# A change to a kernel

A Trainium2 kernel in raw Bass. Each change is traced through the code before it is run; then its result is given, and at the end why.

## The inputs

From the reference program:

~~~python
D_MODEL = 1024
BATCH = 1
SEQ = 1024
DEPTH = 2
DEC_BATCH = 8
DEC_SEQ = 8
PAST_LEN = 4096
PAGE_SIZE = 128
N_MIXERS = 2
N_ATT_LAYERS = (DEPTH + 1) // 2
N_SG_LAYERS = DEPTH // 2
HEAD_DIM = 128
N_HEADS = D_MODEL // HEAD_DIM
N_KV_HEADS = 2
GROUP = N_HEADS // N_KV_HEADS
IDX_HEADS = 4
IDX_DIM = 64
IDX_SCALE = (IDX_DIM ** -0.5) * (IDX_HEADS ** -0.5)
TOPK_MAX = 256
Q_BLOCK = 64
CHUNK = 128
SG_WIDTH = D_MODEL
SG_GROUPS = 8
SG_GROUP_DIM = SG_WIDTH // SG_GROUPS
D_FF = -(-8 * D_MODEL // (3 * 256)) * 256
ATT_SIZES = (N_HEADS * HEAD_DIM, N_KV_HEADS * HEAD_DIM, N_KV_HEADS * HEAD_DIM,
             IDX_HEADS * IDX_DIM, IDX_DIM, IDX_HEADS)
ATT_IN = sum(ATT_SIZES)
ATT_SPLITS = tuple(int(c) for c in np.cumsum(ATT_SIZES)[:-1])
EPS = 1e-6
kernel_name = "dsa_gmlp_hybrid_decode_step"
_drawn_inputs = setup_inputs
def setup_inputs(seed: int = 0) -> dict:
    key = jax.random.key(seed)
    ks = jax.random.split(key, 24)
    n_pages = PAST_LEN // PAGE_SIZE
    n_used = DEC_BATCH * n_pages
    n_pool = n_used + n_used // 4
    f32 = jnp.float32
    def nrm(k, shape, scale=1.0):
        return jax.random.normal(k, shape, f32) * scale
    perm = jax.random.permutation(ks[0], n_pool)
    page_table = perm[:n_used].reshape(DEC_BATCH, n_pages).astype(jnp.int32)
    return {
        "x_prompt": nrm(ks[1], (BATCH, SEQ, D_MODEL)),
        "x_sample": nrm(ks[2], (DEC_BATCH, DEC_SEQ, D_MODEL)),
        "cache_k": nrm(ks[3], (N_ATT_LAYERS, n_pool, PAGE_SIZE, N_KV_HEADS, HEAD_DIM)),
        "cache_v": nrm(ks[4], (N_ATT_LAYERS, n_pool, PAGE_SIZE, N_KV_HEADS, HEAD_DIM)),
        "cache_kidx": nrm(ks[5], (N_ATT_LAYERS, n_pool, PAGE_SIZE, IDX_DIM)),
        "page_table": page_table,
        "norm_mix": 1.0 + nrm(ks[6], (DEPTH, D_MODEL), 0.02),
        "norm_ffn": 1.0 + nrm(ks[7], (DEPTH, D_MODEL), 0.02),
        "att_w_in": nrm(ks[8], (N_ATT_LAYERS, D_MODEL, ATT_IN), D_MODEL ** -0.5),
        "att_q_norm": 1.0 + nrm(ks[9], (N_ATT_LAYERS, HEAD_DIM), 0.02),
        "att_k_norm": 1.0 + nrm(ks[10], (N_ATT_LAYERS, HEAD_DIM), 0.02),
        "att_w_out": nrm(ks[11], (N_ATT_LAYERS, N_HEADS * HEAD_DIM, D_MODEL), (N_HEADS * HEAD_DIM) ** -0.5),
        "sg_w_in": nrm(ks[12], (N_SG_LAYERS, D_MODEL, 2 * SG_WIDTH), D_MODEL ** -0.5),
        "sg_v_norm": 1.0 + nrm(ks[13], (N_SG_LAYERS, SG_WIDTH), 0.02),
        "sg_w_s": nrm(ks[14], (N_SG_LAYERS, SG_GROUPS, CHUNK, CHUNK), CHUNK ** -0.5),
        "sg_b_s": 1.0 + nrm(ks[15], (N_SG_LAYERS, SG_GROUPS, CHUNK), 0.1),
        "sg_w_out": nrm(ks[16], (N_SG_LAYERS, SG_WIDTH, D_MODEL), SG_WIDTH ** -0.5),
        "ffn_w_gu": nrm(ks[17], (DEPTH, D_MODEL, 2 * D_FF), D_MODEL ** -0.5),
        "ffn_w_down": nrm(ks[18], (DEPTH, D_FF, D_MODEL), D_FF ** -0.5),
    }
def setup_inputs(seed=0):
    import zlib
    import numpy as np
    out = dict(_drawn_inputs(seed))
    spreads = {}
    factors = {'norm_ffn': 2.799, 'att_q_norm': 8.0, 'sg_v_norm': 7.514, 'sg_b_s': 3.913}
    for name, (base, spread) in spreads.items():
        noise = np.random.default_rng([zlib.crc32(name.encode()), seed]).standard_normal(out[name].shape)
        drawn = base * np.exp(spread * noise) if base else spread * noise
        out[name] = __import__('jax').numpy.asarray(drawn.astype(out[name].dtype))
    for name, factor in factors.items():
        out[name] = (out[name] * factor).astype(out[name].dtype)
    return out
~~~

## The kernel

This version passes the check below. Parts that the changes do not touch are left out, as marked.

~~~python
from contextlib import ExitStack
import numpy as np
import concourse.bass as bass
from concourse import mybir
F32 = mybir.dt.float32
F32R = mybir.dt.float32r
BF16 = mybir.dt.bfloat16
I32 = mybir.dt.int32
ALU = mybir.AluOpType
ACT = mybir.ActivationFunctionType
AX = mybir.AxisListType
P = 128
D = 1024
# ... lines 14 to 81 left out
    def at(self, S, name, shape, dtype, slot, more=0):
# ... lines 83 to 91 left out
    def __init__(self, S, sums, columns, width, name="", like=None, out=None):
# ... lines 93 to 145 left out
    def __init__(self, S, x, gain, width, g, tmp, hi, lo, rows=None):
# ... lines 147 to 219 left out
HALF = KH * P
# ... lines 221 to 246 left out
def ffn_operands(S, arena, ahead, later=True):
# ... lines 248 to 299 left out
        before, own, _ = self.steps[j]
# ... lines 301 to 332 left out
        before, own, made = self.steps[j]
# ... lines 334 to 449 left out
def ffn_stage(nc, name, W, own, xT, x_saved, last_saved, a_kept, o_kept, gain, early_sums, arena, ahead, w_gu, w_down, g, nxt=None, coming=None):
# ... lines 451 to 453 left out
    LAST = FT - 1
# ... lines 455 to 460 left out
    with Scope(nc, name) as S:
        ops = ffn_operands(S, arena, ahead)
        wh, wl = (arena.at(S, n, [P, 3, HALF], F32R, 14, 12 * HALF * i) for i, n in enumerate(("w_hi_more", "w_lo_more")))
        E, rows, both, g0 = (arena.at(S, n, [P, w], F32, 14, 24 * HALF + more) for n, w, more in (
# ... lines 465 to 481 left out
        A11, A12, A21, A22 = W.raw[:, 0, 0:HALF], W.raw[:, 0, HALF:D], W.raw[:, 1, 0:HALF], W.raw[:, 1, HALF:D]
# ... lines 483 to 504 left out
        A_S1, A_S2, A_1, A_S3, A_S4, A_22 = range(1, 7)
        FIRST = {A_S1: 1, A_S2: 2, A_1: 0, A_22: 3, A_S3: 4, A_S4: 5}
        w_count = lambda n, what: (FIRST, SECOND)[n][what] if isinstance(n, int) and n < 2 else 6 * n + (what - 1)
        SECOND = {A_1: 6, A_S1: 7, A_S2: 8, A_S3: 9, A_S4: 10, A_22: 11}
        NEEDS = (A_1, A_S1, A_S2, A_1, A_S3, A_S4, A_22)
# ... lines 510 to 531 left out
        def sums_of(z):
            if z < OUTS:
                return E[:, 0:2 * P], E[:, 2 * P:4 * P], more_sums[:, H2:H2 + 2 * P]
            return E[:, 0:3 * P], more_sums[:, 0:3 * P], more_sums[:, 3 * P:6 * P]
# ... lines 536 to 557 left out
        def _(sp):
            def load_set(n):
                sp.wait_ge(w_lo_ready, w_count(n - 1, A_S4))
# ... lines 561 to 584 left out
            def load_raw0(z):
# ... lines 586 to 588 left out
                else:
                    sp.wait_ge(w_lo_ready, w_count(LAST, A_S4))
# ... lines 591 to 716 left out
        def _(act):
# ... lines 718 to 728 left out
            def high_s1(n, free):
                w_high(n, 2, E[:, :], w_sums, sum_count(n, SUM_1), free)
            def high_s2(n, free):
                w_high(n, 3, E[:, :], w_sums, sum_count(n, SUM_2), free)
# ... lines 733 to 736 left out
            def high_s3(n, free):
                w_high(n, 4, A21, w_sums, sum_count(n, SUM_3), free)
            def high_s4(n, free):
                w_high(n, 5, A12, w_sums, sum_count(n, SUM_4), free)
# ... lines 741 to 753 left out
            def prepare(n, at):
                high_s1(n + 1, at + 2)
                high_s2(n + 1, at + 3)
                high_1(n + 1, at + 4)
                silu(n, g0[:, :], g0_ready, s0_ready)
                high_s3(n + 1, at + 5)
                high_s4(n + 1, at + 6)
                silu(n, g1, g1_ready, s1_ready)
# ... lines 762 to 811 left out
            def one_set(n, keeping=()):
# ... lines 813 to 820 left out
                prepare(n, PRODUCTS * n)
# ... lines 822 to 922 left out
        def _(dve):
# ... lines 924 to 941 left out
            def w_low(n, i, what, source):
                dve.wait_ge(w_hi_ready, w_count(n, what))
                h, l = w_parts(i)
                nc.vector.tensor_tensor(l, source, h.bitcast(F32), ALU.subtract).then_inc(w_lo_ready, 1)
            def low_1(n):
                dve.wait_ge(w_hi_ready, w_count(n, A_1))
                nc.vector.tensor_tensor(W.lo[:, 0, :], W.raw[:, 0, :], W.hi[:, 0, :].bitcast(F32),
                                        ALU.subtract).then_inc(w_lo_ready, 1)
            def sum_1(n):
                if isinstance(n, int) and n == 0:
                    dve.wait_ge(own.loaded[1], 16)
                else:
                    dve.wait_ge(w_loaded[1], 16 * n)
                nc.vector.tensor_tensor(E[:, :], A21, A22, ALU.add).then_inc(w_sums, 1)
            def sum_3(n):
                if isinstance(n, int) and n == 0:
                    dve.wait_ge(own.loaded[0], 16)
                else:
                    dve.wait_ge(w_loaded[0], 16 * n)
                nc.vector.tensor_tensor(A21, A11, A21, ALU.subtract).then_inc(w_sums, 1)
            def sum_2(n):
                dve.wait_ge(w_lo_ready, w_count(n, A_S1))
                nc.vector.tensor_tensor(E[:, :], E[:, :], A11, ALU.subtract).then_inc(w_sums, 1)
            def sum_4(n):
                dve.wait_ge(w_lo_ready, w_count(n, A_S2 if isinstance(n, int) and n < 2 else A_1))
                nc.vector.tensor_tensor(A12, A12, E[:, :], ALU.subtract).then_inc(w_sums, 1)
            def combine(out, a, b, at, done):
                dve.wait_ge(products, at)
                nc.vector.tensor_tensor(two(out), pair(b), two(a), ALU.add).then_inc(done, 1)
            def make_u2(n):
                dve.wait_ge(t_ready, n + 1)
                combine(u2, t, 2, PRODUCTS * n + 3, u2_ready)
            def make_u4(n):
                dve.wait_ge(u2_ready, n + 1)
                combine(u4[:, :], u2, 1, PRODUCTS * n + 3, u4_ready)
            def make_g0(n):
                dve.wait_ge(products, PRODUCTS * n + 4)
                nc.vector.tensor_tensor(two(g0[:, :]), pair(0), two(rows[:, 0:H2]), ALU.mult).then_inc(g0_ready, 1)
            def make_c22(n):
                dve.wait_ge(u4_ready, n + 1)
                combine(c22, u4[:, :], 3, PRODUCTS * n + 5, c22_ready)
            def make_g1(n):
                combine(g1, u4[:, :], 2, PRODUCTS * n + 6, c12_ready)
                dve.wait_ge(c12_ready, n + 1)
                nc.vector.tensor_tensor(g1, g1, rows[:, H2:TOK], ALU.mult).then_inc(g1_ready, 1)
            def scale_s0(n):
                dve.wait_ge(s0_ready, n + 1)
                nc.vector.tensor_tensor(g0[:, :], g0[:, :], rows[:, 0:H2], ALU.mult).then_inc(s0_scaled, 1)
            def finish(n, left, right, free):
                dve.wait_ge(s1_ready, n + 1)
                nc.vector.tensor_tensor(g1, g1, rows[:, H2:TOK], ALU.mult).then_inc(s1_scaled, 1)
                combine(c21, u2, 3, PRODUCTS * n + 7, c21_ready)
                dve.wait_ge(s1_scaled, n + 1)
                for sem, count in free:
                    dve.wait_ge(sem, count)
                nc.vector.tensor_tensor(right, g1, c22, ALU.mult).then_inc(act_ready, 1)
                dve.wait_ge(s0_scaled, n + 1)
                dve.wait_ge(c21_ready, n + 1)
                nc.vector.tensor_tensor(left, g0[:, :], c21, ALU.mult).then_inc(act_ready, 1)
            def finish_first(m):
                free = () if isinstance(m, int) and m == 0 else (
                    (kept_lo, kept_count(m - 1, T3)), (kept_sums, kept_sum(m - 1, T4)))
                finish(2 * m, a0, a1, free)
            def finish_second(m):
                free = () if isinstance(m, int) and m == 0 else ((kept_lo, kept_count(m - 1, T4)),)
                finish(2 * m + 1, b21, b22, free)
            def finish_flat(n):
                finish(n, a0, a1, ((act_stored, 32 * (n - FLAT)),))
            def keep_low(m, i):
                dve.wait_ge(kept_hi, kept_count(m, i))
                j = STAGE_OF[i][0]
                nc.vector.tensor_tensor(stage_lo[j], raw_block[i], stage_hi[j].bitcast(F32), ALU.subtract).then_inc(kept_lo, 1)
            def keep_sum(out, a, b, waits):
                for sem, count in waits:
                    dve.wait_ge(sem, count)
                nc.vector.tensor_tensor(out, a, b, ALU.subtract).then_inc(kept_sums, 1)
            def first_low(m):
                keep_low(m, B11)
                keep_sum(a0, a1, a0, ((kept_lo, kept_count(m, B11)),))
                keep_low(m, T1)
            def more_low(m):
                keep_sum(a0, b22, a0, ((act_ready, 4 * m + 4), (kept_lo, kept_count(m, T1))))
                keep_sum(a1, b22, a1, ((kept_sums, kept_sum(m, T1)),))
                keep_low(m, B21)
                keep_sum(b21, b21, a0, ((kept_sums, kept_sum(m, T2)), (kept_lo, kept_count(m, B21))))
                keep_low(m, T2)
                keep_low(m, T3)
# ... lines 1029 to 1034 stand in the diff
                sum_3(n + 1)
                sum_2(n + 1)
                make_u2(n)
                make_u4(n)
                w_low(n + 1, 3, A_S2, E[:, :])
                make_g0(n)
                low_1(n + 1)
                sum_4(n + 1)
                make_c22(n)
                w_low(n + 1, 4, A_S3, A21)
                make_g1(n)
                scale_s0(n)
                w_low(n + 1, 5, A_S4, A12)
            sum_1(0)
            w_low(0, 2, A_S1, E[:, :])
            sum_3(0)
            sum_2(0)
            take(T2)
            w_low(0, 3, A_S2, E[:, :])
            low(T2, KH - 1)
            low(B21, KH - 1)
            w_low(0, 6, A_22, A22)
            dve.wait_ge(summed, 1)
            nc.vector.tensor_tensor(sums_in[:, :], bank(6)[:, 0:NTT], early_sums[:, :], ALU.add).then_inc(mean_in, 1)
            dve.wait_ge(mean_in, 1)
            R.begin(nc, dve)
            take(T3)
            take(T4)
            w_low(0, 4, A_S3, A21)
            sum_4(0)
            R.rest(nc, dve)
            for k in range(KH - 1):
                low(T3, k)
            w_low(0, 5, A_S4, A12)
            low(T3, KH - 1)
            make_u2(0)
            make_u4(0)
            for k in range(KH):
                low(B22, k)
            dve.wait_ge(rows_ready, 3)
            make_g0(0)
            sum_1(1)
            low(T4, 0)
            low(T4, 1)
            make_c22(0)
            low(T4, 2)
            low(T4, 3)
            low_1(1)
            w_low(1, 2, A_S1, E[:, :])
            sum_3(1)
            sum_2(1)
            w_low(1, 3, A_S2, E[:, :])
            make_g1(0)
            sum_4(1)
            w_low(1, 4, A_S3, A21)
            scale_s0(0)
            w_low(1, 5, A_S4, A12)
# ... lines 1092 to 1098 stand in the diff
            prepare(2)
            finish_first(1)
            w_low(3, 6, A_22, A22)
            last_low(0)
            first_low(1)
            prepare(3)
            with dve.Fori(2, FOLDED) as r:
                finish_second(r - 1)
                w_low(2 * r, 6, A_22, A22)
                more_low(r - 1)
                prepare(2 * r)
                finish_first(r)
                w_low(2 * r + 1, 6, A_22, A22)
                last_low(r - 1)
                first_low(r)
                prepare(2 * r + 1)
            finish_second(FOLDED - 1)
            w_low(FLAT, 6, A_22, A22)
            more_low(FOLDED - 1)
            prepare(FLAT)
            finish_first(FOLDED)
            w_low(FLAT + 1, 6, A_22, A22)
            last_low(FOLDED - 1)
            prepare(FLAT + 1)
            with dve.Fori(FLAT + 2, LAST) as r:
                finish_flat(r - 1)
                w_low(r, 6, A_22, A22)
                prepare(r)
            finish_flat(LAST - 1)
            w_low(LAST, 6, A_22, A22)
            def d_sum1(z):
                dve.wait_ge(*lower_loaded(z))
                if z:
                    dve.wait_ge(d_lo_ready, d_count(z - 1, D_S1))
                else:
                    dve.wait_ge(w_lo_ready, w_count(LAST, A_S2))
                    dve.wait_ge(w_sums, sum_count(LAST, SUM_4))
                nc.vector.tensor_tensor(sums_of(z)[0], lower(z)[0], lower(z)[1], ALU.add).then_inc(d_sums, 1)
            def d_sum3(z):
                dve.wait_ge(d_loaded[0], 32 * (z + 1))
                dve.wait_ge(d_sums, d_sum(z, DSUM_1))
                nc.vector.tensor_tensor(lower(z)[0], A11[:, 0:columns(z)], lower(z)[0], ALU.subtract).then_inc(d_sums, 1)
            def d_sum2(z):
                dve.wait_ge(d_sums, d_sum(z, DSUM_1))
                if z:
                    dve.wait_ge(d_lo_ready, d_count(z - 1, D_S2))
                    dve.wait_ge(d_sums, d_sum(z - 1, DSUM_4))
                nc.vector.tensor_tensor(sums_of(z)[1], sums_of(z)[0], A11[:, 0:columns(z)], ALU.subtract).then_inc(d_sums, 1)
            def d_sum4(z):
                dve.wait_ge(d_sums, d_sum(z, DSUM_2))
                if z:
                    dve.wait_ge(d_lo_ready, d_count(z - 1, D_S4))
                nc.vector.tensor_tensor(sums_of(z)[2], A12[:, 0:columns(z)], sums_of(z)[1], ALU.subtract).then_inc(d_sums, 1)
            def d_low(z, what):
                w = columns(z)
                dve.wait_ge(d_hi_ready, d_count(z, what))
                if what == D_1:
                    nc.vector.tensor_tensor(two_of(W.lo[:, 0, :], w), two_of(W.raw[:, 0, :], w),
                                            two_of(W.hi[:, 0, :], w).bitcast(F32), ALU.subtract).then_inc(d_lo_ready, 1)
                    return
                i, source = {D_S2: (T2, sums_of(z)[1]), D_S3: (T3, lower(z)[0]), D_S1: (T1, sums_of(z)[0]), D_22: (T4, lower(z)[1]),
                             D_S4: (B22, sums_of(z)[2])}[what]
                h, l = w_parts(SLOT[i])
                nc.vector.tensor_tensor(l[:, 0:w], source, h[:, 0:w].bitcast(F32), ALU.subtract).then_inc(d_lo_ready, 1)
            def d_add(z, n):
                dve.wait_ge(d_products, PRODUCTS * z + n + 1)
                before = BEFORE[n]
                dve.wait_ge(*read_of(z if before < n else z - OUTS, before))
                if OUTS <= z < 2 * OUTS and n == 6:
                    dve.wait_ge(back_added, 2 * (z - OUTS) + 1)
                elif z >= 2 * OUTS:
                    dve.wait_ge(back_added, 2 * OUTS)
                out = target(z, n)
                nc.vector.tensor_tensor(two(out), pair(bank_of(z, n)), two(out), ALU.add).then_inc(d_added, 1)
            def add_back(z, h):
                dve.wait_ge(x_back, 32 * (z - OUTS + 1))
                dve.wait_ge(*read_of(z - OUTS, 6))
                dve.wait_ge(*read_of(z, 3 if h == 0 else 5))
                out = xT[:, sets[z][1] + KH * h, :]
                nc.vector.tensor_tensor(out, out, back[:, h, :], ALU.add).then_inc(back_added, 1)
# ... lines 1179 to 1182 left out
            make_u2(LAST)
            make_u4(LAST)
            make_g0(LAST)
            d_low(0, D_1)
            make_c22(LAST)
# ... lines 1188 to 1190 left out
            make_g1(LAST)
            scale_s0(LAST)
# ... lines 1193 to 1439 left out
def store_stage(nc, xT, y_prompt, y_sample, arena, g):
# ... lines 1441 to 1443 left out
    DEEP, HALF = 4, D // 2
# ... lines 1445 to 1498 left out
def gate_stage(nc, W, own, nxt, xT, last_saved, gain, v_gain, early_sums, arena, x_low, u_kept, v_rstd, M, x_parts, sgv_out, w_in, w_s,
               b_s, g):
    SETS = KT
    LAST = SETS - 1
# ... lines 1503 to 1505 left out
    with Scope(nc, "sgin") as S:
# ... lines 1507 to 1509 left out
        E, v_acc, v_sq = (arena.at(S, n, [P, w], F32, 30, 24 * HALF + more) for n, w, more in (
# ... lines 1511 to 1521 left out
        A11, A12, A21, A22 = W.raw[:, 0, 0:HALF], W.raw[:, 0, HALF:D], W.raw[:, 1, 0:HALF], W.raw[:, 1, HALF:D]
# ... lines 1523 to 1536 left out
        A_S1, A_S2, A_1, A_S3, A_S4, A_22 = range(6)
        ORDERS = {0: (A_S1, A_S2, A_22, A_S3, A_S4), 1: (A_1, A_S1, A_S2, A_S3, A_S4, A_22)}
        STEADY = (A_S1, A_S2, A_1, A_S3, A_S4, A_22)
        w_count = lambda n, what: max(0, 6 * n - 1) + 1 + ORDERS.get(n, STEADY).index(what)
        NEEDS = (A_1, A_S1, A_S2, A_1, A_S3, A_S4, A_22)
# ... lines 1542 to 1578 left out
        def _(sp):
            def load_set(n):
                sp.wait_ge(w_lo_ready, w_count(n - 1, A_S4))
# ... lines 1582 to 1594 left out
            sp.wait_ge(w_lo_ready, w_count(SETS - 1, A_S4))
# ... lines 1596 to 1628 left out
        def _(act):
# ... lines 1630 to 1640 left out
            def high_s1(n, free):
                w_high(2, E[:, :], w_sums, sum_count(n, SUM_1), free)
            def high_s2(n, free):
                w_high(3, E[:, :], w_sums, sum_count(n, SUM_2), free)
# ... lines 1645 to 1648 left out
            def high_s3(n, free):
                w_high(4, A21, w_sums, sum_count(n, SUM_3), free)
            def high_s4(n, free):
                w_high(5, A12, w_sums, sum_count(n, SUM_4), free)
# ... lines 1653 to 1762 left out
                    act.wait_ge(small_turned, 1)
                    nc.scalar.activation(ws_small[:, :, :], small_tr[0:NS, :].rearrange("p (k t) -> p k t", k=KT),
                                         ACT.Copy).then_inc(small_copied, 1)
                if i == LEFT_AT + 1:
                    V_left.scalar(nc, act)
                if i == NEXT_AT:
                    nxt.high(nc, act)
        @block.vector
        def _(dve):
            def low(i, k):
                dve.wait_ge(xw_hi, split_count(i, k))
                nc.vector.tensor_tensor(ops.lo(i, k), block_of(xT, i, k), ops.hi(i, k).bitcast(F32),
                                        ALU.subtract).then_inc(xw_lo, 1)
            def take(i):
                k = KH - 1
                first, second = block_of(xT, T1, k), block_of(xT, T3, k)
                if i == T2:
                    dve.wait_ge(last_scaled, 1)
                    nc.vector.tensor_tensor(first, block_of(xT, B22, k), first, ALU.subtract).then_inc(t_made, 1)
                elif i == T3:
                    dve.wait_ge(last_scaled, 1)
                    nc.vector.tensor_tensor(second, block_of(xT, B22, k), second, ALU.subtract).then_inc(t_made, 1)
                else:
                    dve.wait_ge(t_made, sum_later(T2, k))
                    dve.wait_ge(xw_lo, split_count(B21, k))
                    own_block = block_of(xT, T4, k)
                    nc.vector.tensor_tensor(own_block, own_block, first, ALU.subtract).then_inc(t_made, 1)
            def w_low(n, i, what, source):
                dve.wait_ge(w_hi_ready, w_count(n, what))
                h, l = w_parts(i)
                nc.vector.tensor_tensor(l, source, h.bitcast(F32), ALU.subtract).then_inc(w_lo_ready, 1)
            def low_1(n):
                dve.wait_ge(w_hi_ready, w_count(n, A_1))
                nc.vector.tensor_tensor(W.lo[:, 0, :], W.raw[:, 0, :], W.hi[:, 0, :].bitcast(F32),
                                        ALU.subtract).then_inc(w_lo_ready, 1)
            def sum_1(n):
                if n == 0:
                    dve.wait_ge(own.loaded[1], 16)
                else:
                    dve.wait_ge(w_loaded[1], 16 * n)
                nc.vector.tensor_tensor(E[:, :], A21, A22, ALU.add).then_inc(w_sums, 1)
            def sum_3(n):
                if n == 0:
                    dve.wait_ge(own.loaded[0], 16)
                else:
                    dve.wait_ge(w_loaded[0], 16 * n)
                nc.vector.tensor_tensor(A21, A11, A21, ALU.subtract).then_inc(w_sums, 1)
            def sum_2(n):
                dve.wait_ge(w_lo_ready, w_count(n, A_S1))
                nc.vector.tensor_tensor(E[:, :], E[:, :], A11, ALU.subtract).then_inc(w_sums, 1)
            def sum_4(n):
                dve.wait_ge(w_lo_ready, w_count(n, A_1 if n > 1 else A_S2))
                nc.vector.tensor_tensor(A12, A12, E[:, :], ALU.subtract).then_inc(w_sums, 1)
            def make_u2(n):
                dve.wait_ge(t_ready, n + 1)
                dve.wait_ge(products, product_count(n, 2))
                nc.vector.tensor_tensor(two(u2), pair(2), two(t), ALU.add).then_inc(u2_ready, 1)
            def make_u4(n):
                dve.wait_ge(u2_ready, n + 1)
                dve.wait_ge(products, product_count(n, 2))
                nc.vector.tensor_tensor(two(u4), pair(1), two(u2), ALU.add).then_inc(u4_ready, 1)
            def by_rows(n, c):
                right = slice(0, H2) if c in (C11, C21) else slice(H2, TOK)
                nc.vector.tensor_tensor(result(n, c), result(n, c), rows[:, right], ALU.mult).then_inc(normed, 1)
            def make_c11(n):
                if n == 0:
                    dve.wait_ge(rows_ready, 3)
                    dve.wait_ge(t_made, len(SUMS_LATER))
                    dve.wait_ge(xw_lo, split_count(T2, KH - 1))
                elif n == 1:
                    dve.wait_ge(xw_lo, split_count(T3, KH - 1))
                elif n < KH:
                    dve.wait_ge(u_stored, 64 * (n - 1))
                elif n == KH:
                    dve.wait_ge(xw_lo, len(SPLIT_LATER))
                elif n == KH + 2:
                    dve.wait_ge(u_stored, 64 * KH)
                dve.wait_ge(products, product_count(n, 3))
                nc.vector.tensor_tensor(two(result(n, C11)), pair(0), two(rows[:, 0:H2]), ALU.mult).then_inc(normed, 1)
            def make_c22(n):
                dve.wait_ge(u4_ready, n + 1)
                dve.wait_ge(products, product_count(n, 4))
                nc.vector.tensor_tensor(two(result(n, C22)), pair(3), two(u4), ALU.add).then_inc(c22_ready, 1)
                dve.wait_ge(c22_ready, n + 1)
                by_rows(n, C22)
            def make_c12(n):
                dve.wait_ge(products, product_count(n, 5))
                nc.vector.tensor_tensor(two(result(n, C12)), pair(2), two(u4), ALU.add).then_inc(c12_ready, 1)
                dve.wait_ge(c12_ready, n + 1)
                by_rows(n, C12)
            def make_c21(n):
                dve.wait_ge(products, product_count(n, 6))
                nc.vector.tensor_tensor(two(result(n, C21)), pair(3), two(u2), ALU.add).then_inc(c21_ready, 1)
                dve.wait_ge(c21_ready, n + 1)
                by_rows(n, C21)
            def add_square(n, c):
                j = square_count(n, c)
                if n < KH or j <= 2:
                    return
                half = v_acc[:, 0:H2] if c in (C11, C21) else v_acc[:, H2:TOK]
                dve.wait_ge(v_squared, j)
                if j > 3:
                    dve.wait_ge(v_added, j - 3)
                nc.vector.tensor_tensor(half, half, v_sq[:, :], ALU.add).then_inc(v_added, 1)
            sum_1(0)
            w_low(0, 2, A_S1, E[:, :])
            sum_3(0)
            sum_2(0)
            take(T2)
            w_low(0, 3, A_S2, E[:, :])
            low(T2, KH - 1)
            low(B21, KH - 1)
            w_low(0, 6, A_22, A22)
            dve.wait_ge(summed, 1)
            nc.vector.tensor_tensor(sums_in[:, :], bank(6)[:, 0:NTT], early_sums[:, :], ALU.add).then_inc(mean_in, 1)
            dve.wait_ge(mean_in, 1)
            R.begin(nc, dve)
            take(T3)
            take(T4)
            w_low(0, 4, A_S3, A21)
            sum_4(0)
            R.rest(nc, dve)
            low(T3, KH - 2)
            w_low(0, 5, A_S4, A12)
            low(T3, KH - 1)
            make_u2(0)
            make_u4(0)
            for k in range(KH):
                low(B22, k)
            make_c11(0)
            sum_1(1)
            low(T4, 0)
            low(T4, 1)
            make_c22(0)
            low(T4, 2)
            low(T4, 3)
            low_1(1)
            w_low(1, 2, A_S1, E[:, :])
            sum_3(1)
            sum_2(1)
            w_low(1, 3, A_S2, E[:, :])
            make_c12(0)
            sum_4(1)
            w_low(1, 4, A_S3, A21)
            w_low(1, 5, A_S4, A12)
            for n in range(1, LAST):
# ... lines 1909 to 1926 stand in the diff
                add_square(n, C22)
                w_low(n + 1, 5, A_S4, A12)
            make_c21(LAST - 1)
            add_square(LAST - 1, C12)
            w_low(LAST, 6, A_22, A22)
            add_square(LAST - 1, C21)
            make_u2(LAST)
            make_u4(LAST)
            def bias_part(j):
                r = M.ROW[j]
                if j:
                    dve.wait_ge(bias_split, 2 * j)
                nc.vector.tensor_copy(M.bias[r:M.HIGH, :], M.rest[r:M.HIGH, :]).then_inc(bias_split, 1)
            def bias_rest(j):
                r = M.ROW[j]
                dve.wait_ge(bias_split, 2 * j + 1)
                nc.vector.tensor_tensor(M.rest[r:M.HIGH, :], M.rest[r:M.HIGH, :], M.bias[r:M.HIGH, :],
                                        ALU.subtract).then_inc(bias_split, 1)
            dve.wait_ge(M.bias_loaded, 16 * len(M.ROW))
            bias_part(0)
            bias_rest(0)
            make_c22(LAST)
            bias_part(1)
            make_c12(LAST)
            add_square(LAST, C22)
            bias_rest(1)
            add_square(LAST, C12)
            bias_part(2)
            make_c11(LAST)
            dve.wait_ge(v_right_sums, 1)
            V_right.begin(nc, dve)
            for h in range(2):
                dve.wait_ge(ws_turned, h + 1)
                nc.vector.tensor_copy(wsT[:, 4 * h:4 * h + 4, :],
                                      ws_tr[h].rearrange("p (q t) -> p q t", q=4)).then_inc(ws_copied, 1)
            add_square(LAST, C11)
            V_right.rest(nc, dve)
            make_c21(LAST)
            def u_low(i):
                t, h = steps[i]
                sl = (slice(None), slice(4 * h, 4 * h + 4), slice(t * P, t * P + rows_of(t)))
                dve.wait_ge(hi_ready, i + 1)
                nc.vector.tensor_tensor(lo[sl], u[sl], hi[sl].bitcast(F32), ALU.subtract).then_inc(lo_ready, 1)
            for i, (tt, h) in enumerate(steps):
                sl = (slice(None), slice(4 * h, 4 * h + 4), slice(tt * P, tt * P + rows_of(tt)))
                if h == 0:
                    dve.wait_ge(u_loaded[tt], 16)
                dve.wait_ge(mixed, i + 1)
                mixed_i = mx[i % 2].rearrange("p (q t) -> p q t", q=4)[:, :, 0:rows_of(tt)]
                nc.vector.tensor_tensor(u[sl], mixed_i, u[sl], ALU.mult).then_inc(gated, 1)
                if i == 1:
                    add_square(LAST, C21)
                    dve.wait_ge(normed, result_count(LAST, C21))
                if i:
                    u_low(i - 1)
                if i == LEFT_AT:
                    dve.wait_ge(v_left_sums, 1)
                    V_left.begin(nc, dve)
                if i == LEFT_AT + 2:
                    V_left.rest(nc, dve)
                if i == NEXT_AT + 1:
                    nxt.low(nc, dve)
            u_low(len(steps) - 1)
        FREE = {0: c11_ready, 1: u4_ready, 2: c12_ready, 4: c21_ready}
        FREE_NOW = {3: t_ready, 5: u2_ready, 6: c22_ready}
        @block.tensor
        def _(pe):
            def product(n, p):
                if n or NEEDS[p] != A_1:
                    pe.wait_ge(w_lo_ready, w_count(n, NEEDS[p]))
                if p == 0 and n:
                    pe.wait_ge(normed, result_count(n - 1, C11))
                elif p in FREE and n:
                    pe.wait_ge(FREE[p], n)
                if p in FREE_NOW:
                    pe.wait_ge(FREE_NOW[p], n + 1)
                w_hi, w_lo = w_parts(SLOT[p])
                for k in range(KH):
                    if n == 0 and (p, k) in SPLIT_LATER:
                        pe.wait_ge(xw_lo, split_count(p, k))
                    for c in range(2):
                        for j, (w, x) in enumerate(((w_hi, ops.hi), (w_hi, ops.lo), (w_lo, ops.hi))):
                            last = nc.tensor.matmul(bank(2 * PAIR[p] + c)[:, 0:QC], w[:, k * P:(k + 1) * P],
                                                    x(p, k)[:, c * QC:(c + 1) * QC],
                                                    start=FRESH[p] and k == 0 and j == 0, stop=k == KH - 1 and j == 2,
                                                    skip_group_check=True)
                last.then_inc(products, 1)
            product(0, 0)
            pe.wait_ge(last_squared, 1)
            column_sums(nc, bank(6), rows, g["ones"]).then_inc(summed, 1)
            product(0, 1)
            product(0, 2)
            pe.wait_ge(R.link, R.READY)
            for i, (t0, t1, b) in enumerate(((0, 4, 7), (4, 8, 6), (8, NTT, 7))):
                if i == 2:
                    pe.wait_ge(rows_ready, 1)
                for tt in range(t0, t1):
                    skip = tt * P - min(tt * P, TOK - P)
                    last = nc.tensor.matmul(bank(b)[:, (tt - t0) * P:(tt - t0 + 1) * P - skip],
                                            R.r[:, tt:tt + 1].to_broadcast([P, P]), g["ident"][:, skip:P],
                                            start=True, stop=True)
                last.then_inc(spread, 1)
            product(0, 3)
            pe.wait_ge(rows_ready, 3)
            for p in range(4, PRODUCTS):
# ... lines 2032 to 2114 left out
    def __init__(self, S, name, sets, level, by_act, by_dve, first=0, junk=None):
# ... lines 2116 to 3303 left out
    LAST = BANKS + VALUES_LATER
# ... lines 3305 to 3321 left out
    for S in range(LAST):
# ... lines 3323 to 3715 left out
~~~

## The check

Each version is built for the chip and then run in the instruction-level simulator with its race detector on. The run must end, and the outputs must be finite and agree with the reference within bounds. A version can fail by a data race, a semaphore race, a deadlock, NaN or inf, wrong values, a read of memory that it has not written, or a refusal by the build. The simulator fills memory that was never written with NaN and refuses most reads of bytes that still belong to an earlier tile.

## Change 1, to the kernel above

~~~diff
--- before.py
+++ after.py
@@ -1029,6 +1029,22 @@
             def last_low(m):
                 keep_low(m, B22)
                 keep_low(m, T4)
+            def prepare_first(n):
+                make_u2(n)
+                make_u4(n)
+                sum_1(n + 1)
+                w_low(n + 1, 2, A_S1, E[:, :])
+                sum_3(n + 1)
+                sum_2(n + 1)
+                make_c22(n)
+                w_low(n + 1, 3, A_S2, E[:, :])
+                make_g0(n)
+                low_1(n + 1)
+                sum_4(n + 1)
+                w_low(n + 1, 4, A_S3, A21)
+                make_g1(n)
+                scale_s0(n)
+                w_low(n + 1, 5, A_S4, A12)
             def prepare(n):
                 sum_1(n + 1)
                 w_low(n + 1, 2, A_S1, E[:, :])
@@ -1092,7 +1108,7 @@
             finish_first(0)
             w_low(1, 6, A_22, A22)
             first_low(0)
-            prepare(1)
+            prepare_first(1)
             finish_second(0)
             w_low(2, 6, A_22, A22)
             more_low(0)
@@ -1909,18 +1925,25 @@
                 make_c21(n - 1)
                 add_square(n - 1, C12)
                 w_low(n, 6, A_22, A22)
+                if n == 1:
+                    make_u2(n)
+                    make_u4(n)
                 sum_1(n + 1)
                 w_low(n + 1, 2, A_S1, E[:, :])
                 sum_3(n + 1)
+                if n == 1:
+                    make_c22(n)
                 sum_2(n + 1)
-                make_u2(n)
-                make_u4(n)
+                if n > 1:
+                    make_u2(n)
+                    make_u4(n)
                 w_low(n + 1, 3, A_S2, E[:, :])
                 add_square(n - 1, C21)
                 make_c11(n)
                 low_1(n + 1)
                 sum_4(n + 1)
-                make_c22(n)
+                if n > 1:
+                    make_c22(n)
                 add_square(n, C11)
                 w_low(n + 1, 4, A_S3, A21)
                 make_c12(n)
~~~

### Trace

1. The hunks in order.
- Hunk 1 adds `prepare_first(n)` to the ffn vector program. It has the calls of `prepare`, with `make_u2`/`make_u4` put first and `make_c22` put before `w_low(n + 1, 3, ...)` and `make_g0`. It touches u2, u4, c22, E, A21, A12, pairs 1, 2, 3 and 0, and the semaphores `w_sums`, `w_lo_ready`, `u2_ready`, `u4_ready`, `c22_ready`, `g0_ready`.
- Hunk 2 calls it for set 1 in place of `prepare(1)`.
- Hunk 3, in `gate_stage`, moves u2/u4 before `sum_1(n + 1)` for n == 1, and `make_c22(1)` between `sum_3(2)` and `sum_2(2)`, ahead of `make_c11(1)`. It touches pairs 2, 1, 3, `result(1, C22)`, `c22_ready` and `normed`.

2. ffn counts on `w_lo_ready`. For set 2, `w_count` is 12 + what - 1: A_S1 12, A_S2 13, A_1 14, A_S3 15, A_S4 16. `prepare_first(1)` issues the lows as S1, S2, `low_1`, S3, S4, which is that order. `SECOND` ends with A_22 at 11, issued by `w_low(1, 6, A_22, A22)` before it. The sums stay in the order 1, 3, 2, 4, so `w_sums` keeps its meaning too.

3. ffn data on E, A21 and A12. Could a sum overwrite what ACT still reads? `sum_2(2)` waits for A_S1's low, which waits for `high_s1`, the reader of E. `sum_4(2)` waits `w_count(2, A_1)` = 14, from `low_1(2)`, issued just before it; count 14 also covers A_S2's low at 13, the last reader of E's second sum. The guards hold.

4. ffn deadlock: can `make_u2(1)` block at the head? It needs `t_ready` 2 and `products` 7 + 3 = 10. Products 0 to 2 of set 1 need lows A_1, A_S1, A_S2 of set 1, made before. ACT's printed `prepare` starts with `high_s1(2, at + 2)`, which needs `sum_1(2)`, now behind `make_u2(1)`. ACT's copy to t for set 1 must therefore come before it; that line is among the omitted ones, as are ffn's PE waits. The printed `one_set` has omitted lines before its `prepare(n, ...)`, so nothing printed shows a cycle.

5. ffn `make_c22(1)` needs `products` 12, that is products 3 and 4. Product 4 uses A_S3 of set 1 (`w_low(1, 4, ...)`, already issued). Pair 3 was last read by c21 of set 0 in `finish_first(0)`, issued before. Old c22 was read by the `right` multiply of that same `finish`, earlier in DVE's queue. `high_1(2, at + 4)` needs only product 3. On ACT `silu(1, g0)` comes after `high_1`; `make_g0(1)` is issued before `w_low(2, 4, A_S3, ...)`, the first low behind that silu. `high_s4` needs product 5, whose need is A_S4 of set 1, and u2 is now earlier. No cycle appears here.

6. Gate, u2/u4 for n = 1. Products 0, 1, 2 of set 1 wait for `normed` `result_count(0, C11)`, `u4_ready` 1 and `c12_ready` 1; all were made during set 0's prologue. Lows A_1, A_S1, A_S2 of set 1 are made before the loop. `make_u2(1)` also needs `t_ready` 2 from ACT, whose place is omitted. Moving u2 early frees product 5 sooner.

7. Gate, `make_c22(1)` before `sum_2(2)`. It needs product 4 of set 1. PE's product 4 waits `c21_ready` 1, given by `make_c21(0)` at the top of this trip, and product 3 waits `t_ready` 2. Neither waits for c11 of set 1. ACT's `high_s2(2)` waits for `sum_2(2)`, but nothing on PE up to product 4 needs set 2's highs. It can proceed.

8. What else does `make_c22` do? It ends with `by_rows(n, C22)`, which does `.then_inc(normed, 1)`. `make_c11` also ends with `.then_inc(normed, 1)`. Both count on one semaphore, so order matters. Before the change: set 0 gives C11 1, C22 2, C12 3, then `make_c21(0)` in trip 1 gives 4. Set 1 gave C11 5, C22 6, C12 7, and C21 8 in trip 2. After the change, C22(1) is increment 5 and C11(1) is increment 6.

9. Does a count definition follow the swap? `result_count` lies in an omitted part that the diff does not alter. For the old program to guard C11(1) exactly, `result_count(1, C11)` has to be 5. The prefix of four increments is fixed, so 5 now announces C22.

10. Who uses it? PE: `if p == 0 and n: pe.wait_ge(normed, result_count(n - 1, C11))`. For n = 2 this wait is meant to protect pair 0 until `make_c11(1)` has read it. At 5 it is met by C22(1), while c11(1) is still behind `sum_2(2)`, `w_low(2, 3, ...)` and `add_square`. Product(2, 0) then writes banks 0 and 1 with `start`. One other wait stands in front: `w_lo_ready` at `w_count(2, A_1)`, from `low_1(2)`, which DVE issues after `make_c11(1)`. That holds it by queue order alone. The Trainium skill's page on VectorE calls its queue strict FIFO but warns that the DRAIN is not a data-visibility fence.

11. The stores. `dve.wait_ge(u_stored, 64 * (n - 1))` shows 64 per set, four DMAs of 16, matching four results per set. The results leave through DMAs on another queue, and the only completion signal common to the four is `normed`. A store of `result(1, C11)` waiting for 5 may start once C22(1) is done, before c11(1) writes the block. The exact store lines are omitted, so this is the likely rather than the shown victim; a store waiting for a whole set at 8 would be unharmed.

12. The moved guard. `make_c11(1)` holds `dve.wait_ge(xw_lo, split_count(T3, KH - 1))`, which stood before any write of set 1's result. C22(1) is now written ahead of it. The lows of T3 are DVE's own and were issued long before, and C22(1) waits on product 4, so by time this is harmless. The add_square calls for sets 0 and 1 return at once since `n < KH`.

13. Later trips. After trip 1 the total is again 7 after `make_c12(1)`, so counts from C12(1) on agree, and n > 1 keeps the old order. Only the pair C11(1)/C22(1) is exchanged.

14. Weighing. The ffn half keeps its orders. The gate half swaps two increments of `normed` while its count table stays. Whoever waits for C11 of set 1 is released by C22 of set 1, leaving the c11 access unordered against any such waiter that no other wait holds. The increments are all DVE's, in fixed order, so a semaphore race is less apt than a data race on the result block; wrong values would come behind it. The forecast is a data race.

Verdict before the run: it fails with a data race (chance of passing: 14 in 100).

### Result

The version failed with a data race.

~~~text
RaceCondition: Single-core race (core 0)
WRITE(trunk_xT) without proper synchronization with prior op WRITE(trunk_xT) which is Activation instruction #1199, but this WRITE is only synchronized with Activation instructions through #1197.
Prior Instruction I-16851 : ACT Activation wait:S[sgin_normed]>=5 out=[dt.float32@trunk_xT_set+544:[[8704, 128], [1, 544]]] in=[dt.float32@trunk_xT_set+544:[[8704, 128], [1, 544]], 0, 1, 0] func=ActivationFunctionType.Gelu_apprx_tanh  update:S[sgin_gelu_ready]++1
Current Instruction I-17332 : DVE TensorTensor wait:S[sgin_products]>=11 out=[dt.float32@trunk_xT_set+544:[[8704, 128], [1, 544]]] in=[dt.float32@sgin_acc_set:[[4096, 128], [512, 2], [1, 272]], dt.float32@sgin_rows_16663_set:[[1088, 128], [1, 544]]] op=AluOpType.mult  update:S[sgin_normed]++1
~~~

## Trying a fix

Step 9 found it; the shown victim is neither step 11's store nor pair 0. ACT's in-place Gelu at `trunk_xT+544` waits for `sgin_normed` 5, now C22(1)'s. `make_c11(1)`, waiting for `sgin_products` 11, writes there later. C11 must again precede C22, both ahead of `sum_2(2)`.

~~~diff
--- before.py
+++ after.py
@@ -1933,4 +1933,5 @@
                 sum_3(n + 1)
                 if n == 1:
+                    make_c11(n)
                     make_c22(n)
                 sum_2(n + 1)
@@ -1940,5 +1941,6 @@
                 w_low(n + 1, 3, A_S2, E[:, :])
                 add_square(n - 1, C21)
-                make_c11(n)
+                if n > 1:
+                    make_c11(n)
                 low_1(n + 1)
                 sum_4(n + 1)
~~~

`normed` again counts C11(1) as 5, C22(1) as 6 and C12(1) as 7, so the Gelu follows its writer. The moved call waits for product 3, while `make_c22(1)` beside it already waits for product 4, so no new deadlock appears. Its `xw_lo` guard travels with it. What remains is an omitted earlier reader of that xT block that only the wait in `w_low(2, 3, ...)` ordered, or a fault hidden later; both look unlikely. Chance of passing: 88 in 100.

The patched version passed the check.

The pass confirms that C11(1) first restores the counts of `normed`; the earlier C11 brought no reported fault. It is simulator evidence, as the patched version was not run on a chip. The patch cures the fault and keeps every early call, putting one more multiply before `sum_2(2)`. "C11 must again precede C22" is too strong: only C22's `by_rows` raises `normed`, so its add, which raises `c22_ready`, could stay first.

## Why change 1 failed

The rule comes from the code: `normed` is one counter, and each waiter takes a result's place in DVE's issue order as its name. `make_c22` ends in `by_rows(n, C22)`, which increments it.

Before the change the fifth increment came from the multiply of `make_c11(1)` itself, which protected the block.

A chip would be harmed: the engines run independently, as the Trainium skill states. Gelu may act on the block's old contents, and C11 may then land without it (not run).

The trace in hindsight. The forecast of a data race was right. Steps 8 and 9 decided it.

Step 3 is false in "the last reader of E's second sum": `sum_4(2)` itself reads E afterwards.

Step 11 is false in "the only completion signal common to the four is `normed`": the Gelu takes `normed` and raises `sgin_gelu_ready`. Its store waiting for 5 was a guess on left-out lines.

Step 10's collision on pair 0 was not reported. Its wait on `normed` shares the miscounted 5, which the patched version restores; but the wait on `w_lo_ready` in front already held product(2, 0) behind `make_c11(1)`. Step 10 names the wrong page for "strict FIFO": the Trainium skill says it on its pages on TensorE and PSUM.

Steps 4 to 6 leaned on omitted ACT and PE lines; the patched version keeps both early u2/u4 orders and passed, which settles those deadlock doubts for the simulator.

To carry over. When a helper is moved past another and both increment one counting semaphore, list the increments by number before and after, and check what each fixed wait count now announces, including waits on other engines that rewrite the block in place.
